# A change to a kernel

A Trainium2 kernel in raw Bass. Each change is traced through the code before it is run; then its result is given, and at the end why.

## The inputs

From the reference program:

~~~python
D_MODEL = 1024
BATCH = 1
SEQ = 2048
DEPTH = 2
CHUNK = 64
D_MIX = D_MODEL
HEAD_DIM = 64
ATT_WIDTH = D_MIX // 2
ATT_HEADS = ATT_WIDTH // HEAD_DIM
ATT_KV_HEADS = ATT_HEADS // 4
ATT_GROUP = ATT_HEADS // ATT_KV_HEADS
KV_WIDTH = ATT_KV_HEADS * HEAD_DIM
WINDOW = 128
WINDOW_CHUNKS = WINDOW // CHUNK
POOL_WIDTH = D_MIX // 4
POOL_WINDOWS = (2, 4, 8, 16)
POOL_GROUPS = len(POOL_WINDOWS)
POOL_GROUP_DIM = POOL_WIDTH // POOL_GROUPS
RET_WIDTH = D_MIX // 4
RET_HEADS = RET_WIDTH // HEAD_DIM
ROPE_BASE = 10000.0
IN_SIZES = (ATT_WIDTH, KV_WIDTH, KV_WIDTH, POOL_WIDTH, RET_WIDTH, RET_WIDTH, RET_WIDTH, RET_WIDTH)
D_IN = sum(IN_SIZES)
IN_SPLITS = [int(s) for s in np.cumsum(IN_SIZES)[:-1]]
N_EXPERTS = 32
N_EXPERT_GROUPS = 8
EXPERTS_PER_GROUP = N_EXPERTS // N_EXPERT_GROUPS
TOP_K = 2
D_EXPERT = D_MODEL // 2
EPS = 1e-6
kernel_name = "hybrid_swa_pool_retention_grouped_moe"
_drawn_inputs = setup_inputs
def setup_inputs(seed: int = 0) -> dict:
    key = jax.random.key(seed)
    ks = jax.random.split(key, 16)
    f32 = jnp.float32
    n = lambda k, shape, sc: jax.random.normal(k, shape, f32) * sc
    return {
        "x": n(ks[0], (BATCH, SEQ, D_MODEL), 1.0),
        "norm_mix": 1.0 + n(ks[1], (DEPTH, D_MODEL), 0.1),
        "w_in": n(ks[2], (DEPTH, D_MODEL, D_IN), D_MODEL ** -0.5),
        "q_norm": 1.0 + n(ks[3], (DEPTH, HEAD_DIM), 0.1),
        "k_norm": 1.0 + n(ks[4], (DEPTH, HEAD_DIM), 0.1),
        "sinks": n(ks[5], (DEPTH, ATT_HEADS), 0.5),
        "pool_w": n(ks[6], (DEPTH, POOL_GROUPS, POOL_GROUP_DIM, POOL_GROUP_DIM), POOL_GROUP_DIM ** -0.5),
        "pool_scale": 1.0 + n(ks[7], (DEPTH, POOL_WIDTH), 0.1),
        "w_out": n(ks[8], (DEPTH, D_MIX, D_MODEL), 0.5 * D_MIX ** -0.5),
        "norm_ffn": 1.0 + n(ks[9], (DEPTH, D_MODEL), 0.1),
        "router_w": n(ks[10], (D_MODEL, N_EXPERTS), D_MODEL ** -0.5),
        "router_b": n(ks[11], (N_EXPERTS,), 0.01),
        "w_gate": n(ks[12], (DEPTH, N_EXPERTS, D_MODEL, D_EXPERT), D_MODEL ** -0.5),
        "w_up": n(ks[13], (DEPTH, N_EXPERTS, D_MODEL, D_EXPERT), D_MODEL ** -0.5),
        "w_down": n(ks[14], (DEPTH, N_EXPERTS, D_EXPERT, D_MODEL), 0.5 * D_EXPERT ** -0.5),
    }
def setup_inputs(seed=0):
    import zlib
    import numpy as np
    out = dict(_drawn_inputs(seed))
    spreads = {}
    factors = {'sinks': 6.636}
    for name, (base, spread) in spreads.items():
        noise = np.random.default_rng([zlib.crc32(name.encode()), seed]).standard_normal(out[name].shape)
        drawn = base * np.exp(spread * noise) if base else spread * noise
        out[name] = __import__('jax').numpy.asarray(drawn.astype(out[name].dtype))
    for name, factor in factors.items():
        out[name] = (out[name] * factor).astype(out[name].dtype)
    return out
~~~

## The kernel

This version passes the check below. Parts that the changes do not touch are left out, as marked.

~~~python
from contextlib import ExitStack
import numpy as np
import concourse.bass as bass
from concourse import mybir
P = 128
SEQ, D, DEPTH = 2048, 1024, 2
TILES = SEQ // P
DC = D // P
DIN = 2048
HD = 64
QW, KVW, UW, RW = 512, 128, 256, 256
Q0, K0, V0 = 0, QW, QW + KVW
U0 = V0 + KVW
RQ0 = U0 + UW
RV0, RG0 = RQ0 + 2 * RW, RQ0 + 3 * RW
NE, DE = 32, 512
FC = DE // P
NT = 168
WIDTHS = (NT,) * 6 + (160,) * 2 + (155,) * 2 + (150,) * 3 + (140,) * 3 + (135,) * 8 + (P,) * 8
GROUPS = tuple(-(-w // 32) for w in WIDTHS)
TURN_GROUPS = sum(GROUPS)
LANE_GROUPS = tuple(sum(GROUPS[b::2]) for b in range(2))
GMAX = max(GROUPS)
PIECE = D // 4
ROUNDS = -(-SEQ // NT)
STRIDE = ROUNDS * NT
PADS = 512
EPS = 1e-6
BIG = 1e30
FIRST = 4096
ARENA = 25016
WINDOWS = (2, 4, 8, 16)
F32 = mybir.dt.float32
I32 = mybir.dt.int32
U32 = mybir.dt.uint32
ALU = mybir.AluOpType
ACT = mybir.ActivationFunctionType
X = mybir.AxisListType.X
CONSTS = {}
# ... lines 40 to 46 left out
NCONST = _at
def constant_arrays():
    c = np.zeros((P, NCONST), np.float64)
    def put(name, a):
        at, n = CONSTS[name]
        c[:, at:at + n] = np.asarray(a, np.float64).reshape(P, n)
# ... lines 53 to 72 left out
    put("rev8", np.tile(8 - np.arange(8), (P, 1)))
    put("rev32", np.tile(32 - np.arange(32), (P, 1)))
    put("slot0", np.tile(STRIDE * np.arange(NE), (P, 1)))
    put("thr", np.tile(np.arange(ROUNDS), (P, 1)))
    put("keys", np.tile(32 - np.arange(32) + FIRST * 32 * (np.arange(32) == 0), (P, 1)))
    put("place32", np.tile(np.arange(32), (P, 1)))
    put("per_width", np.tile(1.0 / np.array(WIDTHS), (P, 1)))
    put("offset", np.tile((1.015 + FIRST * (np.arange(32) == 0)) / np.array(WIDTHS), (P, 1)))
    put("token", i)
    put("quarter", np.tile(i // 32, (1, GMAX)))
# ... lines 83 to 85 left out
    at = (np.arange(SEQ) % P + 1)[:, None]
    scale = np.concatenate([gamma[None] ** at, gamma[None] ** -at * HD ** -0.5], 1)
# ... lines 88 to 90 left out
    return {"consts": c.astype(np.float32), "rot": rot.reshape(SEQ, 512).astype(np.float32),
            "pads": pads}
def by_quarters(a, axis):
    n = a.ndim - axis - 1
    a = a.reshape(a.shape[:axis] + (4, DC, 32) + a.shape[axis + 1:])
    return a.swapaxes(axis + 1, axis + 2).reshape(a.shape[:axis] + (D,) + a.shape[a.ndim - n:])
def by_chunks(a):
    return a.reshape(a.shape[:-1] + (4, DC, 32)).swapaxes(-3, -2).reshape(a.shape)
# ... lines 99 to 112 left out
def program(nc, x, small, w_in, w_out, w_gate, w_up, w_down, consts_d, rot_d, pads_d, out):
    hrows = nc.dram_tensor("hrows", (SEQ + PADS, D), F32).ap()
    table = nc.dram_tensor("table", (NE * STRIDE, 2), I32).ap()
    hpieces, opieces = (t.rearrange("t (a c) -> (t a) c", a=4) for t in (hrows, out))
    with ExitStack() as ctx:
        def sb(name, cols, dt=F32):
            return ctx.enter_context(nc.sbuf_tensor(name, [P, cols], dt))
        def sem(name):
            return ctx.enter_context(nc.semaphore(name))
        bank = [ctx.enter_context(nc.psum_tensor(f"bank{i}", [P, 512], F32)) for i in range(8)]
        bA, bB, bC, bD, bE, bF, bIP0, bIP1 = bank
        bIP = [bIP0, bIP1]
        cst = sb("cst", NCONST)
        def const(name, p0=0, p1=P):
            at, n = CONSTS[name]
            return cst[p0:p1, at:at + n]
        ident, before, ones, causal = (const(n) for n in ("ident", "before", "ones", "causal"))
        pool_cur = const("pool_cur").rearrange("p (g n) -> p g n", g=4)
        pool_first = const("pool_first").rearrange("p (g n) -> p g n", g=4)
        pool_prev = const("pool_prev").rearrange("p (g n) -> p g n", g=4)
        wts = sb("wts", 24576)
        win = wts[:, 0:16384].rearrange("p (n d c) -> p n d c", n=4, d=DC)
        wout = wts[:, 16384:24576].rearrange("p (d c) -> p d c", d=DC)
        wexp = wts[:, :].rearrange("p (b g n) -> p b g n", b=2, g=3)
        par = sb("par", 2 * DC + 2 + 8 + 256 + 2 + 256 + 32 + DC)
        gmix8, gffn = par[:, 0:8], par[:, 8:16]
        qg, kg, sink = par[:, 16:17], par[:, 17:18], par[:, 18:26]
        pw = par[:, 26:282].rearrange("p (j e) -> p j e", j=2)
        pscale = par[:, 282:284]
        rw = par[:, 284:540].rearrange("p (d e) -> p d e", d=DC)
        rb = par[:, 540:572]
        gffn8 = par[:, 572:580]
        qgs = sb("qgs", 1)
        base = sb("base", 32)
        rounds = sb("rounds", 1, I32)
        tab = sb("tab", NE * GMAX * 2, I32)[:, :].rearrange("p (i g c) -> p i g c", i=NE, g=GMAX)
        quarter = sb("quarter", GMAX, I32)
        order = sb("order", 32, I32)
        stat = sb("stat", 64)
        rf = [stat[:, 62 + k:63 + k] for k in range(2)]
        newton = sb("newton", 48)
        tok = sb("tok", 2)
        arena = sb("arena", ARENA)
        used = {"mix": 0, "moe": 0}
        def part(phase, n):
            at = used[phase]
            used[phase] = at + n
            assert used[phase] <= ARENA, used
            return arena[:, at:at + n]
        xf, xq = part("mix", D), part("mix", D)
        xr = [part("mix", D) for _ in range(2)]
# ... lines 164 to 189 left out
        r32, oh1, oh2, pick, slots, junk = (part("mix", 32) for _ in range(6))
        g2, g2n = part("mix", 16).rearrange("p (g k) -> p g k", g=8), part("mix", 16).rearrange("p (g k) -> p g k", g=8)
        g8 = [part("mix", 8) for _ in range(6)]
        slotf = part("mix", 2)
        sloti = [sb(f"sloti{b}", 2, I32) for b in range(2)]
        pay = [sb(f"pay{b}", 4, I32) for b in range(2)]
        xg, ysb = ([part("moe", GMAX * PIECE) for _ in range(2)] for _ in range(2))
        xT_all = [part("moe", DC * 32 * GMAX) for _ in range(2)]
        sgm_all, hTm_all = (part("moe", FC * NT) for _ in range(2))
        piece = part("moe", NE * GMAX).bitcast(I32).rearrange("p (i g) -> p i g", i=NE)
        consts_full, pad_rows = sem("consts_full"), sem("pad_rows")
        par_full, wout_full = sem("par_full"), sem("wout_full")
        win_full = [sem(f"win_full{n}") for n in range(4)]
        xr_full, rt_full = ([sem(f"{n}_full{b}") for b in range(2)] for n in ("xr", "rt"))
        xf_full, xq_full, xq_turned = sem("xf_full"), sem("xq_full"), sem("xq_turned")
        x_stored, h_stored, table_clear = sem("x_stored"), sem("h_stored"), sem("table_clear")
        w_full = [[sem(f"w_full{g}{b}") for b in range(2)] for g in range(3)]
        tab_full = [sem(f"tab_full{b}") for b in range(2)]
        slots_written, added = sem("slots_written"), sem("added")
        gathered = [sem(f"gathered{b}") for b in range(2)]
        sumsq_f, rf_ready, hT_ready = sem("sumsq_f"), sem("rf_ready"), sem("hT_ready")
        proj_psum, proj_ready = sem("proj_psum"), sem("proj_ready")
        qk_ready, rope_ready, pe_qkrT = sem("qk_ready"), sem("rope_ready"), sem("pe_qkrT")
        qkT_ready, rT_ready, pe_scores = sem("qkT_ready"), sem("rT_ready"), sem("pe_scores")
        neg_max, exp_done, probs_ready = sem("neg_max"), sem("exp_done"), sem("probs_ready")
        inner_ready, pe_h2T, h2T_ready, pe_router = sem("inner_ready"), sem("pe_h2T"), sem("h2T_ready"), sem("pe_router")
        pe_ykv, kvd_read, ysq_ready, z_ready = sem("pe_ykv"), sem("kvd_read"), sem("ysq_ready"), sem("z_ready")
        exp_gate, silu_ready, yc_ready = sem("exp_gate"), sem("silu_ready"), sem("yc_ready")
        pe_pT, pT_ready, pe_lin, pool_ready = sem("pe_pT"), sem("pT_ready"), sem("pe_lin"), sem("pool_ready")
        pe_ycT, ycT_ready, pe_pv, attn_ready = sem("pe_ycT"), sem("ycT_ready"), sem("pe_pv"), sem("attn_ready")
# ... lines 220 to 229 left out
        x_turned, xT_ready = sem("x_turned"), sem("xT_ready")
        y_turned, y_scaled = sem("y_turned"), sem("y_scaled")
# ... lines 232 to 234 left out
        def gu_at(f, k, w):
            n = 2 * f + k
            return (bC, bD, bE)[n // 3][:, (n % 3) * w:(n % 3) * w + w]
        def at_width(tile, w):
            n = tile.shape[1] // NT
            return tile[:, 0:n * w].rearrange("p (n w) -> p n w", w=w)
        def xT_at(b, w):
            return xT_all[b].rearrange("p (n w) -> p n w", n=DC)[:, :, 0:w]
        def windows(tile, at, n, stride, w):
            g = -(-w // 32)
            step = w // g
            first = tile[:, at:at + 32]
            return bass.AP(first.tensor, first.offset, [first.ap[0], [stride, n], [step, g], [1, 32]])
        def groups_to(i):
            return sum(GROUPS[:i])
        def lane_groups_to(i):
            return sum(GROUPS[i % 2:i + 1:2])
        def wait_alone(e, s, value):
            e.wait_ge(s, value)
            e.sem_inc(passed, 1)
        def steps(e, run):
            run(0, 0, True, False, False)
            run(1, 1, True, True, False)
            with e.Fori(0, (TILES - 4) // 2) as i:
                run(i * 2 + 2, 0, True, True, True)
                run(i * 2 + 3, 1, True, True, True)
            run(TILES - 2, 0, True, True, True)
            run(TILES - 1, 1, True, True, True)
            run(TILES, 0, False, True, True)
            run(TILES + 1, 1, False, False, True)
        def has_next(s):
            return not isinstance(s, int) or s < TILES - 1
        def experts(run):
            for i in range(NE):
                run(i, i // 2, i % 2, WIDTHS[i])
        def half_count(l, s, b):
            if isinstance(s, int):
                return l * (TILES // 2 * 16) + (s // 2 + 1) * 16
            return l * (TILES // 2 * 16) + s * 8 + (16 if b == 0 else 8)
        def read_rounds(e, l):
            wait_alone(e, rounds_ready, l + 1)
            return e.value_load(rounds[0:1, 0:1], min_val=1, max_val=ROUNDS)
        def rows(t):
            return bass.ds(t * P, P)
        @block.sync
        def _(e):
# ... lines 281 to 283 left out
            with e.Fori(0, DEPTH) as l:
                h0 = e.snap(halves)
                def load_x(dst, full, t):
                    with e.If(l == 0):
                        e.dma_start(dst, x[rows(t), :]).then_inc(full, 16)
                    with e.Else():
                        e.dma_start(dst, out[rows(t), :]).then_inc(full, 16)
                def load_par():
                    e.dma_start(par[:, :], small[bass.ds(l, 1)].rearrange("o p n -> p (o n)")).then_inc(par_full, 16)
                def load_pieces(t):
                    with e.If(l == 0):
                        for a in range(4):
                            e.dma_start(xq[32 * a:32 * a + 32, :].rearrange("p (g c) -> p g c", g=4),
                                        x[rows(t), PIECE * a:PIECE * a + PIECE].rearrange("(g s) c -> s g c", g=4)).then_inc(xq_full, 16)
                    with e.Else():
                        for a in range(4):
                            e.dma_start(xq[32 * a:32 * a + 32, :].rearrange("p (g c) -> p g c", g=4),
                                        out[rows(t), PIECE * a:PIECE * a + PIECE].rearrange("(g s) c -> s g c", g=4)).then_inc(xq_full, 16)
                with e.If(l == 0):
                    load_pieces(0)
# ... lines 304 to 315 left out
                def rest():
                    e.dma_start(win[:, 3], w_in[bass.ds(l, 1), :, 1536:2048].rearrange(
                        "o (p d) c -> p (o d) c", p=P)).then_inc(win_full[3], 16)
                    e.dma_start(wout[:, :, :], w_out[bass.ds(l, 1)].rearrange(
                        "o (d p) c -> p (o d) c", p=P)).then_inc(wout_full, 16)
                    with e.If(l == 0):
                        wait_alone(e, x_adds, 1)
                        for k in range(PADS // P):
                            e.dma_start(hrows[SEQ + k * P:SEQ + (k + 1) * P, :], h2n).then_inc(pad_rows, 16)
                            e.dma_start(out[SEQ + k * P:SEQ + (k + 1) * P, :], h2n).then_inc(pad_rows, 16)
                    e.dma_start(table.rearrange("(p n) k -> p (n k)", p=P),
                                pads_d.rearrange("(p n) k -> p (n k)", p=P)).then_inc(table_clear, 16)
                def step(s, b, front, back, tail):
                    t0 = l * TILES + s
                    if tail:
                        wait_alone(e, h2n_ready, t0 - 1)
                        e.dma_start(hrows[rows(s - 2), :], h2n).then_inc(h_stored, 16)
                    if isinstance(s, int) and s == TILES:
                        wait_alone(e, proj_psum, (l + 1) * TILES * 4)
# ... lines 335 to 350 left out
                    if back:
                        wait_alone(e, x_new, t0 * 2)
                        e.dma_start(out[rows(s - 1), :], xr[1 - b]).then_inc(x_stored, 16)
                def load_weights(i, b, n=None):
                    for g in range(2):
                        for k, w in enumerate((w_gate, w_up)):
                            src = w[bass.ds(l, 1), bass.ds(i, 1), :, :].rearrange("o u (p d) f -> p (o u d) f", d=DC)
                            e.dma_start(wexp[:, b, g, k * 2048:(k + 1) * 2048].rearrange("p (d f) -> p d f", d=4),
                                        src[:, 4 * g:4 * g + 4, :]).then_inc(w_full[g][b], 16)
                    if n is not None:
                        wait_alone(e, down_done, n + 1)
                    for k in range(2):
                        src = w_down[bass.ds(l, 1), bass.ds(i, 1), k * 256:(k + 1) * 256, :]
                        e.dma_start(wexp[:, b, 2, k * 2048:(k + 1) * 2048].rearrange("p (f c) -> p f c", f=2),
                                    src.rearrange("o u (f p) c -> p (o u f) c", p=P)).then_inc(w_full[2][b], 16)
                steps(e, step)
                R = read_rounds(e, l)
                wait_alone(e, slots_written, (l + 1) * TILES * 32)
                with e.Fori(0, R) as r:
                    h = e.snap(halves)
                    wait_alone(e, x_adds, h * 2 + 1)
                    def expert(i, half, b, w):
                        n = h * 2 + i
                        index = i if i == 0 else e.value_load(order[0:1, i:i + 1], min_val=0, max_val=NE - 1)
                        slot = e.snap(index * STRIDE + r * w)
                        wait_alone(e, gu_done, n * 2 + 2)
                        g = GROUPS[i]
                        for a in range(4):
                            e.dma_start(tab[32 * a:32 * a + w // g, i, 0:g, :], table[bass.ds(slot, w), :].rearrange(
                                "(g s) c -> s g c", g=g)).then_inc(tab_full[b], 16)
                        if i == 0:
                            with e.If(r > 0):
                                wait_alone(e, down_done, n + 1)
                                load_weights(i, b)
                            wait_alone(e, x_turned, h * 2 + 1)
                        else:
                            load_weights(index, b, n)
                    experts(expert)
                    e.reg_add(halves, halves, NE // 2)
            wait_alone(e, x_adds, e.snap(halves) * 2 + 1)
            e.wait_ge(x_stored, DEPTH * TILES * 16)
            e.wait_ge(h_stored, DEPTH * TILES * 16)
# ... lines 393 to 395 left out
        def _(e):
            e.memset(h2n, 0.0)
            for k in range(2):
                e.memset(v0w[k], 0.0)
                e.memset(upv[k], 0.0)
            e.memset(kTr, 0.0)
            e.drain().then_inc(x_adds, 1)
            e.wait_ge(consts_full, 16)
            e.memset(tab, 0)
            e.tensor_copy(quarter[:, :], const("quarter"))
            e.drain()
            e.tensor_copy(tab[:, :, :, 0], const("spare").unsqueeze(1).to_broadcast([P, NE, GMAX]))
            e.drain()
            halves = e.alloc_register("pool_halves")
            e.reg_mov(halves, 0)
            turns = e.alloc_register("pool_turns")
            e.reg_mov(turns, 0)
            with e.Fori(0, DEPTH) as l:
                def step(s, b, front, back, tail):
# ... lines 415 to 447 left out
                    if tail:
                        wait_alone(e, slots_ready, t0 - 1)
                        for k in range(2):
                            e.indirect_dma_start(
                                table, bass.IndirectOffsetOnAxis(ap=sloti[b][:, k:k + 1].bitcast(U32), axis=0),
                                pay[b][:, 2 * k:2 * k + 2], None).then_inc(slots_written, 16)
                        wait_alone(e, slots_written, (t0 - 1) * 32)
                        e.nop().then_inc(slots_free, 1)
                steps(e, step)
                R = read_rounds(e, l)
                wait_alone(e, h_stored, (l + 1) * TILES * 16)
                wait_alone(e, x_stored, (l + 1) * TILES * 16)
                e.wait_ge(pad_rows, PADS // P * 32)
                with e.Fori(0, R):
                    h = e.snap(halves)
                    turn = e.snap(turns)
                    def gather(i, b, w):
                        wait_alone(e, tab_full[b], h * 64 + (i // 2 + 1) * 64)
                        e.tensor_tensor(piece[:, i, 0:GROUPS[i]], tab[:, i, 0:GROUPS[i], 0], quarter[:, 0:GROUPS[i]], ALU.add)
                        e.drain()
                        if i >= 2:
                            wait_alone(e, x_turned, h * 2 + i - 1)
                        for g in range(GROUPS[i]):
                            e.indirect_dma_start(xg[b][:, g * PIECE:(g + 1) * PIECE], None, hpieces, bass.IndirectOffsetOnAxis(
                                ap=piece[:, i, g:g + 1].bitcast(U32), axis=0)).then_inc(gathered[b], 16)
                    def add(i, b, w):
                        for g in range(GROUPS[i]):
                            wait_alone(e, y_scaled, turn * TURN_GROUPS + groups_to(i) + g + 1)
                            e.indirect_dma_start(opieces, bass.IndirectOffsetOnAxis(
                                ap=piece[:, i, g:g + 1].bitcast(U32), axis=0), ysb[b][:, g * PIECE:(g + 1) * PIECE], None,
                                compute_op=ALU.add).then_inc(added, 16)
                        wait_alone(e, added, (turn * TURN_GROUPS + groups_to(i + 1)) * 16)
                        e.nop().then_inc(x_adds, 1)
                    def expert(i, half, b, w):
                        gather(i, b, w)
                        if i >= 2:
                            add(i - 2, b, WIDTHS[i - 2])
                    experts(expert)
                    for i in (NE - 2, NE - 1):
                        add(i, i % 2, WIDTHS[i])
                    e.reg_add(halves, halves, NE // 2)
                    e.reg_add(turns, turns, 1)
        @block.scalar
        def _(e):
# ... lines 492 to 496 left out
            with e.Fori(0, DEPTH) as l:
                e.wait_ge(par_full, (l + 1) * 16)
                def sumsq_front(s, b):
                    e.wait_ge(xf_full, (l * TILES + s + 1) * 16)
                    a(squares, xf, ACT.Square, accum_out=stat[:, 0:1]).then_inc(sumsq_f, 1)
                sumsq_front(0, 0)
                def step(s, b, front, back, tail):
                    t0 = l * TILES + s
                    o = 1 - b
                    if back:
# ... lines 507 to 510 left out
                        a(kTr[:, :, :, o], bD[:, 0:256].rearrange("p (g c n) -> p g c n", g=2, c=2), ACT.Copy,
                          scale=kg).then_inc(qkT_ready, 1)
                        e.wait_ge(proj_ready, t0 * 4)
                        a(eg, proj[o][:, RG0:RG0 + RW], ACT.Exp, scale=-1.0).then_inc(exp_gate, 1)
                    if front:
                        if has_next(s):
# ... lines 517 to 519 left out
                        e.wait_ge(proj_psum, t0 * 4 + 1)
                        a(proj[b][:, 0:512], bIP0[:, :], ACT.Copy, scale=rf[b]).then_inc(proj_ready, 1)
                    if back:
                        e.wait_ge(neg_max, t0)
# ... lines 524 to 529 left out
                    if front:
                        e.wait_ge(proj_psum, t0 * 4 + 2)
                        a(proj[b][:, 512:1024], bIP1[:, :], ACT.Copy, scale=rf[b]).then_inc(proj_ready, 1)
                    if tail:
                        e.wait_ge(pe_parts, t0 - 1)
                        a(logits4, bA[:, 0:P], ACT.Copy).then_inc(parts_read, 1)
                        e.wait_ge(h2n_ready, t0 - 1)
                        e.wait_ge(pe_router, t0 - 1)
                        a(es, bA[:, 256:288], ACT.Exp, scale=stat[:, 1:2]).then_inc(exp_router, 1)
                    if back:
                        e.wait_ge(pe_ykv, t0)
# ... lines 541 to 543 left out
                    if front:
                        e.wait_ge(proj_psum, t0 * 4 + 3)
                        a(proj[b][:, 1024:1536], bIP0[:, :], ACT.Copy, scale=rf[b]).then_inc(proj_ready, 1)
                    if back:
                        e.wait_ge(pe_pT, t0)
# ... lines 549 to 552 left out
                        for j in range(2):
                            a(mixT[:, 4 + j], bB[:, j * P:(j + 1) * P], ACT.Copy, scale=pscale[:, j:j + 1])
                        e.drain().then_inc(pool_ready, 1)
                    if front:
                        e.wait_ge(proj_psum, t0 * 4 + 4)
                        a(proj[b][:, 1536:2048], bIP1[:, :], ACT.Copy, scale=rf[b]).then_inc(proj_ready, 1)
                    if back:
                        e.wait_ge(pe_pv, t0)
                        a(mixT[:, 0:4].rearrange("p j n -> p (j n)"), bF[:, :], ACT.Copy).then_inc(attn_ready, 1)
                        e.wait_ge(x_new, t0 * 2)
                        a(squares, xr[o], ACT.Square, accum_out=stat[:, 4:5]).then_inc(sumsq_2, 1)
                steps(e, step)
                R = read_rounds(e, l)
                with e.Fori(0, R):
                    h = e.snap(halves)
                    turn = e.snap(turns)
                    def y_scale(i, b):
                        e.wait_ge(y_turned, h * 2 + i + 2)
                        for g in range(GROUPS[i]):
                            y = ysb[b][:, g * PIECE:(g + 1) * PIECE]
                            a(y, y, ACT.Copy, scale=tab[:, i, g, 1:2].bitcast(F32)).then_inc(y_scaled, 1)
                    def expert(i, half, b, w):
                        n = h * 2 + i
                        sgm = at_width(sgm_all, w)
                        if i > 0:
                            y_scale(i - 1, 1 - b)
                        e.wait_ge(gu_done, n * 2 + 5)
                        a(sgm[:, 0:2], bC[:, 0:3 * w].rearrange("p (k n) -> p k n", n=w)[:, 0::2], ACT.Silu).then_inc(silu_done, 1)
                        a(sgm[:, 2], gu_at(2, 0, w), ACT.Silu).then_inc(silu_done, 1)
                        e.wait_ge(gu_done, n * 2 + 6)
                        a(sgm[:, 3], gu_at(3, 0, w), ACT.Silu).then_inc(silu_done, 1)
                    experts(expert)
                    y_scale(NE - 1, 1)
                    e.reg_add(halves, halves, NE // 2)
                    e.reg_add(turns, turns, 1)
        @block.vector
        def _(e):
# ... lines 590 to 593 left out
            e.nop().then_inc(down_done, 2)
            e.nop().then_inc(y_turned, 1)
            halves = e.alloc_register("dve_halves")
            e.reg_mov(halves, 0)
            turns = e.alloc_register("dve_turns")
            e.reg_mov(turns, 0)
            def rstd(dst, src, n):
                w = dst.shape[1]
                val, y, t = newton[:, 0:w], newton[:, 16:16 + w], newton[:, 32:32 + w]
# ... lines 603 to 608 left out
                for k in range(3):
# ... lines 610 to 614 left out
                    e.drain()
            def bc(ap, shape):
                return ap.to_broadcast(shape)
            def norm_front(l, s, b):
                e.wait_ge(sumsq_f, l * TILES + s + 1)
                rstd(rf[b], stat[:, 0:1], D)
                e.nop().then_inc(rf_ready, 1)
            e.wait_ge(consts_full, 16)
            with e.Fori(0, DEPTH) as l:
# ... lines 624 to 628 left out
                def xT_of(s):
                    e.wait_ge(xq_full, (l * TILES + s + 1) * 64)
                    v.transpose(xT.rearrange("p d (g n) -> p g d n", g=4), xq)
                    e.drain().then_inc(xq_turned, 1)
                def hT_of(s):
                    v.tensor_tensor(hT, xT, bc(gmix8.unsqueeze(2), [P, DC, P]), ALU.mult).then_inc(hT_ready, 1)
                e.wait_ge(x_adds, e.snap(halves) * 2 + 1)
                xT_of(0)
                hT_of(0)
                norm_front(l, 0, 0)
                def norm_2(s, o):
                    t0 = l * TILES + s
                    e.wait_ge(sumsq_2, t0)
                    rstd(stat[:, 5:6], stat[:, 4:5], D)
                    v.tensor_scalar(stat[:, 1:2], stat[:, 5:6], -1.0, None, ALU.mult)
                    if isinstance(s, int) and s == 1:
                        e.wait_ge(pad_rows, PADS // P * 32)
                    else:
                        e.wait_ge(h_stored, (t0 - 1) * 16)
                    v.tensor_scalar(h2n, xr[o], stat[:, 5:6], None, ALU.mult).then_inc(h2n_ready, 1)
                def step(s, b, front, back, tail):
                    t0 = l * TILES + s
# ... lines 651 to 682 left out
                    if back:
# ... lines 684 to 694 left out
                        v.tensor_tensor(pr.rearrange("p a g n -> p (a g) n"), pr.rearrange("p a g n -> p (a g) n"),
                                        bc(stat[:, 24:32].unsqueeze(2), [P, 8, P]), ALU.mult).then_inc(probs_ready, 1)
                    if front and has_next(s):
                        norm_front(l, s + 1, o)
# ... lines 699 to 750 left out
                def first_of(vals, width, top, hot, rev):
                    v.tensor_reduce(top, vals, X, ALU.max)
                    e.drain()
                    v.scalar_tensor_tensor(out=r32[:, 0:width], in0=vals, scalar=top, in1=rev, op0=ALU.is_equal, op1=ALU.mult)
                    e.drain()
                    v.tensor_reduce(top, r32[:, 0:width], X, ALU.max)
                    e.drain()
                    v.tensor_scalar(hot, rev, top, None, ALU.is_equal)
                    e.drain()
# ... lines 760 to 841 left out
                e.drain()
                v.tensor_scalar(junk[:, 0:ROUNDS], const("thr"), count[:, 0:1], None, ALU.is_lt)
                e.drain()
                v.tensor_reduce(count[:, 1:2], junk[:, 0:ROUNDS], X, ALU.add)
                e.drain()
                v.tensor_copy(rounds[:, :], count[:, 1:2]).then_inc(rounds_ready, 1)
                R = read_rounds(e, l)
                with e.Fori(0, R):
                    h = e.snap(halves)
                    turn = e.snap(turns)
                    def x_in(i, n, b, w):
                        xT = xT_at(b, w)
                        e.wait_ge(gathered[b], (turn * LANE_GROUPS[b] + lane_groups_to(i)) * 16)
                        if i >= 2:
                            e.wait_ge(gu_done, n * 2 + 2)
                        step = w // GROUPS[i]
                        for g in range(GROUPS[i]):
                            x_piece = xg[b][:, g * PIECE:(g + 1) * PIECE]
                            v.transpose(windows(xT_all[b], g * step, DC, 32 * GMAX, 32), x_piece)
                            e.drain()
                        e.nop().then_inc(x_turned, 1)
                        v.tensor_tensor(xT, xT, bc(gffn8.unsqueeze(2), [P, DC, w]), ALU.mult).then_inc(xT_ready, 1)
                    def y_turn(i, n, b, w):
                        e.wait_ge(down_done, n + 3)
                        if i >= 2:
                            e.wait_ge(x_adds, n)
                        g = GROUPS[i]
                        for k, bk in enumerate((bF, bIP0, bIP1)):
                            m = 3 if k < 2 else 2
                            y = ysb[b][:, 0:g * PIECE].rearrange("p (g d r) -> p d g r", g=g, d=DC)
                            v.transpose(y[:, 3 * k:3 * k + m], windows(bk, 0, m, w, w))
                        e.drain().then_inc(y_turned, 1)
                    x_in(0, h * 2, 0, WIDTHS[0])
                    def expert(i, half, b, w):
                        n = h * 2 + i
                        sgm, hTm = at_width(sgm_all, w), at_width(hTm_all, w)
                        if i >= 1:
                            y_turn(i - 1, n - 1, 1 - b, WIDTHS[i - 1])
                        if i < NE - 1:
                            x_in(i + 1, n + 1, 1 - b, WIDTHS[i + 1])
                        e.wait_ge(silu_done, n * 3 + 1)
                        v.tensor_tensor(hTm[:, 0], sgm[:, 0], gu_at(0, 1, w), ALU.mult).then_inc(hid_ready, 1)
                        e.wait_ge(silu_done, n * 3 + 2)
                        v.tensor_tensor(hTm[:, 1:3], sgm[:, 1:3], bD[:, 0:3 * w].rearrange("p (k n) -> p k n", n=w)[:, 0::2],
                                        ALU.mult).then_inc(hid_ready, 1)
                        e.wait_ge(silu_done, n * 3 + 3)
                        v.tensor_tensor(hTm[:, 3], sgm[:, 3], gu_at(3, 1, w), ALU.mult).then_inc(hid_ready, 1)
                    experts(expert)
                    y_turn(NE - 1, h * 2 + NE - 1, 1, WIDTHS[-1])
                    e.reg_add(halves, halves, NE // 2)
                    e.reg_add(turns, turns, 1)
        @block.tensor
        def _(e):
            halves = e.alloc_register("pe_halves")
            e.reg_mov(halves, 0)
            mm = nc.tensor.matmul
            def tr(dst, src, m=P):
                return nc.tensor.transpose(dst, src, ident[0:m, 0:m])
            e.wait_ge(consts_full, 16)
            with e.Fori(0, DEPTH) as l:
                e.wait_ge(y_turned, e.snap(halves) * 2 + 1)
                e.wait_ge(par_full, (l + 1) * 16)
                def step(s, b, front, back, tail):
                    t0 = l * TILES + s
                    o = 1 - b
                    first = isinstance(s, int) and s == 1
                    def chunk(n, part=(0, DC)):
                        if not front:
                            return
                        if part[0] == 0:
                            if n == 0:
# ... lines 913 to 922 left out
                    def y_at(a, j):
                        return (bE, bF)[a][:, 256 + 64 * j:320 + 64 * j]
                    def rank(t0):
                        e.wait_ge(picks_ready, t0 - 1)
                        mm(bE[:, 384:416], before, pick, start=True, stop=True)
                        mm(bE[:, 416:448], ones, pick, start=True, stop=True).then_inc(pe_rank, 1)
                    if not front:
                        e.wait_ge(rank_read, t0 - 1)
# ... lines 931 to 987 left out
                    if tail:
                        e.wait_ge(parts_read, t0 - 1)
                        mm(bA[:, 256:288], logits4, const("fold"), start=True, stop=True).then_inc(pe_router, 1)
                    if back:
                        u = proj[o][:, U0:U0 + UW]
# ... lines 993 to 1046 left out
                    if back:
                        e.wait_ge(wout_full, (l + 1) * 16)
                        e.wait_ge(pool_ready, t0)
                        for k in range(2):
                            if front:
                                e.wait_ge(proj_ready, t0 * 4 + 3 + k)
                            elif k == 0:
                                e.wait_ge(x_new, (t0 - 2) * 2 + 2)
                            for n, d in enumerate((4, 5, 0, 1, 2, 3, 6, 7)):
                                if n == 2 and k == 0:
                                    e.wait_ge(attn_ready, t0)
                                if n == 6 and k == 0:
                                    e.wait_ge(ycT_ready, t0)
                                i = mm(bIP[k][:, :], mixT[:, d], wout[:, d, 512 * k:512 * k + 512], start=(n == 0), stop=(n == DC - 1))
                            i.then_inc(pe_oproj, 1)
                            if k == 0 and tail:
                                rank(t0)
                steps(e, step)
                e.wait_ge(keys_ready, l + 1)
                mm(bB[:, 0:64], ones, hot_keys[:, :], start=True, stop=True).then_inc(pe_order, 1)
                R = read_rounds(e, l)
                e.wait_ge(x_new, (l + 1) * TILES * 2)
                wait_alone(e, rank_read, (l + 1) * TILES + 1)
                with e.Fori(0, R):
                    h = e.snap(halves)
                    def hidden(b, f, k, d, w):
                        xT = xT_at(b, w)
                        lhs = wexp[:, b, d // 4, k * 2048 + d % 4 * 512 + f * P:k * 2048 + d % 4 * 512 + f * P + P]
                        start = d == 0 and k == 0 and f != 1
                        return mm(gu_at(f, k, w), lhs, xT[:, d, 0:w], start=start, stop=(d == DC - 1), skip_group_check=True)
                    def expert(i, half, b, w):
                        n = h * 2 + i
                        hTm = at_width(hTm_all, w)
                        e.wait_ge(xT_ready, n + 1)
                        wait_alone(e, w_full[0][b], (h + half + 1) * 32)
                        for d in range(4):
                            for k in range(2):
                                for f in range(FC):
                                    hidden(b, f, k, d, w)
                        wait_alone(e, w_full[1][b], (h + half + 1) * 32)
                        for f in range(FC):
                            for k in range(2):
                                for d in range(4, DC):
                                    j = hidden(b, f, k, d, w)
                            if f >= 2:
                                j.then_inc(gu_done, 1)
                        e.wait_ge(y_turned, n + 1)
                        wait_alone(e, w_full[2][b], (h + half + 1) * 32)
                        for f in range(FC):
                            if f != 2:
                                wait_alone(e, hid_ready, n * 3 + (1, 2, 2, 3)[f])
                            for d in range(DC):
                                lhs = wexp[:, b, 2, f * D + d * P:f * D + d * P + P]
                                dst = (bF, bIP0, bIP1)[d // 3][:, (d % 3) * w:(d % 3) * w + w]
                                j = mm(dst, lhs, hTm[:, f, 0:w], start=(f == 0 and d % 3 == 0), stop=(f == FC - 1), skip_group_check=True)
                        j.then_inc(down_done, 1)
                    experts(expert)
                    e.reg_add(halves, halves, NE // 2)
_SMALL = ["norm_mix", "norm_ffn", "q_norm", "k_norm", "sinks", "pool_w", "pool_scale", "router_w", "router_b"]
def kernel(**inputs):
    import concourse.bacc as bacc
    from concourse.bass_utils import run_bass_kernel_spmd
    nc = bacc.Bacc("TRN2", target_bir_lowering=False, num_devices=1)
    inputs = {name: np.ascontiguousarray(a) for name, a in inputs.items()}
    arrays = {"x": inputs["x"].reshape(SEQ, D), "small": small_parameters(*(inputs[n] for n in _SMALL))}
    arrays["w_in"], arrays["w_out"] = by_quarters(inputs["w_in"], 1), inputs["w_out"]
    arrays.update((name, by_quarters(inputs[name], 2)) for name in ("w_gate", "w_up"))
    arrays["w_down"] = by_chunks(inputs["w_down"])
    arrays.update(constant_arrays())
    arrays = {f"in_{name}": a for name, a in arrays.items()}
    args = [nc.dram_tensor(name, a.shape, mybir.dt.from_np(a.dtype), kind="ExternalInput").ap()
            for name, a in arrays.items()]
    out = nc.dram_tensor("out", (SEQ + PADS, D), F32, kind="ExternalOutput").ap()
    program(nc, *args, out)
    r = run_bass_kernel_spmd(nc, [arrays], core_ids=[0]).results[0]["out"]
    return r[:SEQ].reshape(1, SEQ, D)
~~~

## The check

Each version is built for the chip and then run in the instruction-level simulator with its race detector on. The run must end, and the outputs must be finite and agree with the reference within bounds. A version can fail by a data race, a semaphore race, a deadlock, NaN or inf, wrong values, a read of memory that it has not written, or a refusal by the build. The simulator fills memory that was never written with NaN and refuses most reads of bytes that still belong to an earlier tile.

## Change 1, to the kernel above

~~~diff
--- before.py
+++ after.py
@@ -19,7 +19,9 @@
 WIDTHS = (NT,) * 6 + (160,) * 2 + (155,) * 2 + (150,) * 3 + (140,) * 3 + (135,) * 8 + (P,) * 8
 GROUPS = tuple(-(-w // 32) for w in WIDTHS)
 TURN_GROUPS = sum(GROUPS)
-LANE_GROUPS = tuple(sum(GROUPS[b::2]) for b in range(2))
+GATHERS = (0,) + GROUPS[1:]
+LANE_GATHERS = tuple(sum(GATHERS[b::2]) for b in range(2))
+REST = WIDTHS[0] - P
 GMAX = max(GROUPS)
 PIECE = D // 4
 ROUNDS = -(-SEQ // NT)
@@ -147,6 +149,8 @@
         rounds = sb("rounds", 1, I32)
         tab = sb("tab", NE * GMAX * 2, I32)[:, :].rearrange("p (i g c) -> p i g c", i=NE, g=GMAX)
         quarter = sb("quarter", GMAX, I32)
+        tab0 = sb("tab0", 4, I32)[:, :].rearrange("p (k c) -> p k c", k=2)
+        row0 = sb("row0", 2, I32)
         order = sb("order", 32, I32)
         stat = sb("stat", 64)
         rf = [stat[:, 62 + k:63 + k] for k in range(2)]
@@ -196,6 +200,7 @@
         xg, ysb = ([part("moe", GMAX * PIECE) for _ in range(2)] for _ in range(2))
         xT_all = [part("moe", DC * 32 * GMAX) for _ in range(2)]
         sgm_all, hTm_all = (part("moe", FC * NT) for _ in range(2))
+        rows0 = [xg[0][:, 0:D], ysb[0][0:REST, 0:D]]
         piece = part("moe", NE * GMAX).bitcast(I32).rearrange("p (i g) -> p i g", i=NE)
         consts_full, pad_rows = sem("consts_full"), sem("pad_rows")
         par_full, wout_full = sem("par_full"), sem("wout_full")
@@ -207,6 +212,8 @@
         tab_full = [sem(f"tab_full{b}") for b in range(2)]
         slots_written, added = sem("slots_written"), sem("added")
         gathered = [sem(f"gathered{b}") for b in range(2)]
+        tab0_in, tabq_in, rows0_in = sem("tab0_in"), sem("tabq_in"), [sem(f"rows0_in{k}") for k in range(2)]
+        pe_rows0, xT_part = sem("pe_rows0"), sem("xT_part")
         sumsq_f, rf_ready, hT_ready = sem("sumsq_f"), sem("rf_ready"), sem("hT_ready")
         proj_psum, proj_ready = sem("proj_psum"), sem("proj_ready")
         qk_ready, rope_ready, pe_qkrT = sem("qk_ready"), sem("rope_ready"), sem("pe_qkrT")
@@ -247,8 +254,8 @@
             return bass.AP(first.tensor, first.offset, [first.ap[0], [stride, n], [step, g], [1, 32]])
         def groups_to(i):
             return sum(GROUPS[:i])
-        def lane_groups_to(i):
-            return sum(GROUPS[i % 2:i + 1:2])
+        def lane_gathers_to(i):
+            return sum(GATHERS[i % 2:i + 1:2])
         def wait_alone(e, s, value):
             e.wait_ge(s, value)
             e.sem_inc(passed, 1)
@@ -375,9 +382,12 @@
                         slot = e.snap(index * STRIDE + r * w)
                         wait_alone(e, gu_done, n * 2 + 2)
                         g = GROUPS[i]
+                        if i == 0:
+                            e.dma_start(tab0[:, 0], table[bass.ds(slot, P), :]).then_inc(tab0_in, 16)
+                            e.dma_start(tab0[0:REST, 1], table[bass.ds(slot + P, REST), :]).then_inc(tab0_in, 16)
                         for a in range(4):
                             e.dma_start(tab[32 * a:32 * a + w // g, i, 0:g, :], table[bass.ds(slot, w), :].rearrange(
-                                "(g s) c -> s g c", g=g)).then_inc(tab_full[b], 16)
+                                "(g s) c -> s g c", g=g)).then_inc(tab_full[b] if i else tabq_in, 16)
                         if i == 0:
                             with e.If(r > 0):
                                 wait_alone(e, down_done, n + 1)
@@ -402,6 +412,7 @@
             e.drain().then_inc(x_adds, 1)
             e.wait_ge(consts_full, 16)
             e.memset(tab, 0)
+            e.memset(tab0, 0)
             e.tensor_copy(quarter[:, :], const("quarter"))
             e.drain()
             e.tensor_copy(tab[:, :, :, 0], const("spare").unsqueeze(1).to_broadcast([P, NE, GMAX]))
@@ -461,13 +472,25 @@
                 with e.Fori(0, R):
                     h = e.snap(halves)
                     turn = e.snap(turns)
+                    def gather_rows(turn):
+                        wait_alone(e, tab0_in, turn * 32 + 32)
+                        e.tensor_scalar(row0[:, :], tab0[:, :, 0], 0.25, None, ALU.mult)
+                        e.drain()
+                        for k, n in enumerate((P, REST)):
+                            e.indirect_dma_start(rows0[k], None, hrows, bass.IndirectOffsetOnAxis(
+                                ap=row0[0:n, k:k + 1].bitcast(U32), axis=0)).then_inc(rows0_in[k], 16)
                     def gather(i, b, w):
-                        wait_alone(e, tab_full[b], h * 64 + (i // 2 + 1) * 64)
+                        if i == 0:
+                            gather_rows(turn)
+                        if i == 0:
+                            wait_alone(e, tabq_in, turn * 64 + 64)
+                        else:
+                            wait_alone(e, tab_full[b], turn * (NE // 2 - 1 + b) * 64 + (i // 2 + b) * 64)
                         e.tensor_tensor(piece[:, i, 0:GROUPS[i]], tab[:, i, 0:GROUPS[i], 0], quarter[:, 0:GROUPS[i]], ALU.add)
                         e.drain()
                         if i >= 2:
                             wait_alone(e, x_turned, h * 2 + i - 1)
-                        for g in range(GROUPS[i]):
+                        for g in range(GATHERS[i]):
                             e.indirect_dma_start(xg[b][:, g * PIECE:(g + 1) * PIECE], None, hpieces, bass.IndirectOffsetOnAxis(
                                 ap=piece[:, i, g:g + 1].bitcast(U32), axis=0)).then_inc(gathered[b], 16)
                     def add(i, b, w):
@@ -566,6 +589,11 @@
                 with e.Fori(0, R):
                     h = e.snap(halves)
                     turn = e.snap(turns)
+                    w0 = WIDTHS[0]
+                    e.wait_ge(pe_rows0, turn + 1)
+                    for d in range(4, DC):
+                        a(xT_at(0, w0)[:, d, 0:P], bB[:, (d - 4) * P:(d - 3) * P], ACT.Copy, scale=gffn8[:, d:d + 1])
+                    e.drain().then_inc(xT_part, 1)
                     def y_scale(i, b):
                         e.wait_ge(y_turned, h * 2 + i + 2)
                         for g in range(GROUPS[i]):
@@ -851,7 +879,7 @@
                     turn = e.snap(turns)
                     def x_in(i, n, b, w):
                         xT = xT_at(b, w)
-                        e.wait_ge(gathered[b], (turn * LANE_GROUPS[b] + lane_groups_to(i)) * 16)
+                        e.wait_ge(gathered[b], (turn * LANE_GATHERS[b] + lane_gathers_to(i)) * 16)
                         if i >= 2:
                             e.wait_ge(gu_done, n * 2 + 2)
                         step = w // GROUPS[i]
@@ -871,7 +899,13 @@
                             y = ysb[b][:, 0:g * PIECE].rearrange("p (g d r) -> p d g r", g=g, d=DC)
                             v.transpose(y[:, 3 * k:3 * k + m], windows(bk, 0, m, w, w))
                         e.drain().then_inc(y_turned, 1)
-                    x_in(0, h * 2, 0, WIDTHS[0])
+                    xT0 = xT_at(0, WIDTHS[0])
+                    e.wait_ge(pe_rows0, turn + 1)
+                    v.tensor_tensor(xT0[:, 0:4, 0:P], bA[:, :].rearrange("p (d n) -> p d n", d=4),
+                                    bc(gffn8[:, 0:4].unsqueeze(2), [P, 4, P]), ALU.mult)
+                    v.tensor_tensor(xT0[:, :, P:], bF[:, 0:DC * REST].rearrange("p (d n) -> p d n", d=DC),
+                                    bc(gffn8.unsqueeze(2), [P, DC, REST]), ALU.mult).then_inc(xT_ready, 1)
+                    e.drain().then_inc(x_turned, 1)
                     def expert(i, half, b, w):
                         n = h * 2 + i
                         sgm, hTm = at_width(sgm_all, w), at_width(hTm_all, w)
@@ -894,6 +928,8 @@
         def _(e):
             halves = e.alloc_register("pe_halves")
             e.reg_mov(halves, 0)
+            turns = e.alloc_register("pe_turns")
+            e.reg_mov(turns, 0)
             mm = nc.tensor.matmul
             def tr(dst, src, m=P):
                 return nc.tensor.transpose(dst, src, ident[0:m, 0:m])
@@ -1069,6 +1105,16 @@
                 wait_alone(e, rank_read, (l + 1) * TILES + 1)
                 with e.Fori(0, R):
                     h = e.snap(halves)
+                    turn = e.snap(turns)
+                    e.wait_ge(y_turned, h * 2 + 1)
+                    for k, n in enumerate((P, REST)):
+                        wait_alone(e, rows0_in[k], turn * 16 + 16)
+                        for d in range(DC):
+                            dst = (bA, bB)[d // 4][:, d % 4 * P:d % 4 * P + P] if k == 0 else bF[:, d * REST:(d + 1) * REST]
+                            for a in range(4):
+                                at = a * PIECE + d * 32
+                                j = mm(dst[32 * a:32 * a + 32], rows0[k][:, at:at + 32], ident[0:n, 0:n], start=True, stop=True)
+                    j.then_inc(pe_rows0, 1)
                     def hidden(b, f, k, d, w):
                         xT = xT_at(b, w)
                         lhs = wexp[:, b, d // 4, k * 2048 + d % 4 * 512 + f * P:k * 2048 + d % 4 * 512 + f * P + P]
@@ -1078,6 +1124,8 @@
                         n = h * 2 + i
                         hTm = at_width(hTm_all, w)
                         e.wait_ge(xT_ready, n + 1)
+                        if i == 0:
+                            wait_alone(e, xT_part, turn + 1)
                         wait_alone(e, w_full[0][b], (h + half + 1) * 32)
                         for d in range(4):
                             for k in range(2):
@@ -1102,6 +1150,7 @@
                         j.then_inc(down_done, 1)
                     experts(expert)
                     e.reg_add(halves, halves, NE // 2)
+                    e.reg_add(turns, turns, 1)
 _SMALL = ["norm_mix", "norm_ffn", "q_norm", "k_norm", "sinks", "pool_w", "pool_scale", "router_w", "router_b"]
 def kernel(**inputs):
     import concourse.bacc as bacc
~~~

### Trace

1. Hunks in order.
- Constants: `GATHERS` has 0 for expert 0. `LANE_GATHERS` replaces `LANE_GROUPS`. `REST` = 168-128 = 40.
- SBUF: `tab0` (4 int32) and `row0` (2 int32) per partition.
- Views: `rows0` = `xg[0][:, 0:1024]` and `ysb[0][0:40, 0:1024]`.
- Six semaphores: `tab0_in`, `tabq_in`, two `rows0_in`, `pe_rows0`, `xT_part`.
- Sync: two loads into `tab0`; expert 0's four `tab` loads now count on `tabq_in`.
- Pool: memset of `tab0`; `gather_rows`; new `tab_full` arithmetic; no piece gathers for expert 0.
- Scalar: copies bB into xT chunks 4..7, columns 0..127.
- Vector: `x_in(0)` becomes two multiplies from bA and bF, then a drain.
- Tensor: 64 identity matmuls into bA, bB and bF; a wait on `xT_part`; a `turns` register.

2. Layout. In the old path, piece row 4t+a sits on partition 32a+s, and 32x32 transposes give xT[32a+c, d, j] = h[token j, 256a+32d+c]. The new path is `mm(dst[32a:32a+32], rows0[k][:, at:at+32], ident[0:n,0:n])` with `at = a*PIECE + d*32`. It gives out[c, j] = h[j, 256a+32d+c] on partitions 32a+c, which is identical. Column order: the old group g, step 28, placed table[slot+28g+s] at column 28g+s. The new loads put table[slot+0..127] and table[slot+128..167] at columns 0..127 and 128..167. `y_scale` and `add` still use the old `tab` and `piece` in that same order.

3. Is `row0 = tab0 * 0.25` a token? `piece = tab + quarter`, with quarter = partition//32, indexes `hpieces`, whose row is 4t+a. Stored values must therefore be 4t, and a quarter of that is exact in fp32. Spare entries have to name pad rows of `hrows`, which are zeroed from `h2n` and waited for on `pad_rows`. The pad contents in constant_arrays are left out. An identity matmul would spread a NaN through 0*NaN, but all 128 and all 40 rows are gathered from written rows, so nothing unwritten enters.

4. Semaphore counts. `tab0_in` gains 32 per turn and is waited at turn*32+32. `tabq_in` gains 64 and is waited at turn*64+64. For `tab_full[0]`: i=2 waits 64, i=30 waits 15*64, and the per-turn factor is NE//2-1+0 = 15. For `tab_full[1]`: i=1 waits 64, i=31 waits 16*64, factor 16. `gathered[0]` counts experts 2,4,..,30, with i=2 waiting 16*6; lane 1 is unchanged. `x_turned` still rises once per expert.

5. Can two experts' loads mix on one `tab_full` lane? Expert i+2's load waits for `gu_done` at (n+2)*2+2 = n*2+6, the last hidden increment of expert i. For i≥1 that follows the gather which already passed its `tab_full` wait. Across turns, sync holds at `x_adds` h*2+1, so `tab0_in` and `tabq_in` are also consumed before they grow again.

6. `tab[:, 0]` ordering, the less obvious chain: pool issues the row gathers before waiting on `tabq_in`, so could scalar's `y_scale(0)` read `tab[:, 0, g, 1:2]` unordered with its load? `y_scale(0)` waits `y_turned` for expert 0. Vector runs `x_in(1)` inside `expert(0)`, before `y_turn(0)`, and `x_in(1)` waits `gathered[1]`. Pool issues that gather after the `tabq_in` wait in its own program. The chain load, pool, gather, vector, scalar is complete.

7. Arena on the first trip. moe offsets: xg at 0..3071, ysb[0] at 3072..4607. mix offsets: xf 0, xq 1024, xr[0] 2048, xr[1] 3072..4095. So `rows0[1]` lands early on xr[1], which tile 15 uses. Its readers include scalar's Square (`sumsq_2`), vector's `h2n` multiply (`h2n_ready`, then `h_stored`) and the store (`x_stored`). Pool waits for all `h_stored` and `x_stored` before the turn loop, so the overlay is free.

8. Reuse in later turns. Before turn 1, pool has passed `added` for expert 30, so ysb[0] is no longer being read. Vector's `x_in(30)` precedes the `y_turned` that leads to `y_scaled` for expert 31, so xg[0] is free too. Within a turn, expert 2's gather into xg[0] waits `x_turned` h*2+1, raised only after vector saw `pe_rows0`. `y_turn(0)` writes ysb[0] after that same wait. `row0` is rewritten only after its old gathers landed, through the same chain.

9. PSUM. bA and bB belong to no expert matmul. On the first turn PE has passed `read_rounds`: vector raises `rounds_ready` after the `pe_order` work, and no printed scalar instruction after `steps` reads a bank before its own `read_rounds`. Scalar's late bA read feeds the routing that precedes `rounds_ready`; those vector lines are partly left out. bF: PE waits `y_turned` h*2+1, which at turn 1 is 33 = 1+32, so `y_turn(31)` has drained. Afterwards, vector's bA and bF reads finish at `xT_ready` and scalar's bB reads at `xT_part`, and expert 0 on PE waits for both before its down-projection touches bF.

10. Does one `xT_ready` cover both vector multiplies? The Trainium skill's PSUM page describes the VectorE queue as strict FIFO, and the passing `norm_2` signals its earlier `stat[:, 1:2]` write through the later `h2n_ready`. The writes are disjoint: vector takes chunks 0..3 at 0..127 and all chunks at 128..167; scalar takes chunks 4..7 at 0..127. Old readers of xT_all[0] (expert 30) are earlier on PE than the matmul that raises `pe_rows0`. The next writer, `x_in(2)`, waits `gu_done` of expert 0, which follows `xT_part`.

11. Operand legality. Outputs start at partitions 0, 32, 64, 96 with 32 columns of weights; the skill's TensorE page allows column tiles exactly there. Both row tiles start at partition 0. bF needs 8*40 = 320 of 512 words; bA and bB are filled 4*128. Every matmul has start and stop, so clearing a bank's bits disturbs no accumulation. Each vector multiply has one PSUM input. Pool touches only SBUF and DRAM.

12. Deadlock? Turn start: sync issues `tab0` and `tab` loads, pool gathers, PE transposes, vector and scalar fill xT, and vector raises `x_turned`. Only then does sync go on to expert 1. The first row gathers need nothing from expert 1. PE's `y_turned` wait needs only the previous turn's vector work. No cycle.

13. Space: `tab0` and `row0` add 24 bytes before padding. The constant widths are partly left out, so the total cannot be formed; the growth is small. Table bounds: the largest r is 12, 12*168+168 = 2184 = STRIDE. `memset(tab0)` precedes the drain that comes before pool's slot scatters, which sync waits for through `slots_written`.

14. Weighing: no fault follows from the printed lines. The riskiest new access is the row gather into ysb[0] over xr[1], closed by `wait_alone(e, x_stored, ...)` together with `h_stored`. Remaining doubt lies in the left-out spare constants, SBUF headroom and unseen bank readers. The forecast is a pass.

Verdict before the run: it passes the check (chance of passing: 83 in 100).

### Result

The version passed the check.

## Why change 1 passed

A near version failed with a semaphore race:

~~~text
SemaphoreRace: SP (I-762) increments semaphore 124:tab_full0 from 64 to 80 and is not ordered after Pool (I-2684)'s wait for it >= 64, which can be met by SP (I-670) (incremented it to 16), SP (I-671) (incremented it to 32), SP (I-672) (incremented it to 48), SP (I-673) (incremented it to 64) and also by SP (I-671) (incremented it to 32), SP (I-672) (incremented it to 48), SP (I-673) (incremented it to 64) and this update: on hardware the wait may pass after either.
~~~

From that version to this one:

~~~diff
--- before.py
+++ after.py
@@ -213,5 +213,5 @@
         slots_written, added = sem("slots_written"), sem("added")
         gathered = [sem(f"gathered{b}") for b in range(2)]
-        tab0_in, rows0_in = sem("tab0_in"), [sem(f"rows0_in{k}") for k in range(2)]
+        tab0_in, tabq_in, rows0_in = sem("tab0_in"), sem("tabq_in"), [sem(f"rows0_in{k}") for k in range(2)]
         pe_rows0, xT_part = sem("pe_rows0"), sem("xT_part")
         sumsq_f, rf_ready, hT_ready = sem("sumsq_f"), sem("rf_ready"), sem("hT_ready")
@@ -388,5 +388,5 @@
                         for a in range(4):
                             e.dma_start(tab[32 * a:32 * a + w // g, i, 0:g, :], table[bass.ds(slot, w), :].rearrange(
-                                "(g s) c -> s g c", g=g)).then_inc(tab_full[b], 16)
+                                "(g s) c -> s g c", g=g)).then_inc(tab_full[b] if i else tabq_in, 16)
                         if i == 0:
                             with e.If(r > 0):
@@ -483,5 +483,8 @@
                         if i == 0:
                             gather_rows(turn)
-                        wait_alone(e, tab_full[b], h * 64 + (i // 2 + 1) * 64)
+                        if i == 0:
+                            wait_alone(e, tabq_in, turn * 64 + 64)
+                        else:
+                            wait_alone(e, tab_full[b], turn * (NE // 2 - 1 + b) * 64 + (i // 2 + b) * 64)
                         e.tensor_tensor(piece[:, i, 0:GROUPS[i]], tab[:, i, 0:GROUPS[i], 0], quarter[:, 0:GROUPS[i]], ALU.add)
                         e.drain()
@@ -1106,5 +1109,5 @@
                     e.wait_ge(y_turned, h * 2 + 1)
                     for k, n in enumerate((P, REST)):
-                        e.wait_ge(rows0_in[k], turn * 16 + 16)
+                        wait_alone(e, rows0_in[k], turn * 16 + 16)
                         for d in range(DC):
                             dst = (bA, bB)[d // 4][:, d % 4 * P:d % 4 * P + P] if k == 0 else bF[:, d * REST:(d + 1) * REST]
~~~

The near version broke at the count for expert 0's four `tab` loads. SP issues expert 2's loads once `gu_done` reaches expert 0's last hidden increment. In the kernel before the change that ordered them after Pool's `tab_full` wait: Pool waited, gathered, `x_in(0)` waited on `gathered[0]`, and PE waited on `xT_ready`.

The change feeds expert 0 through `tab0`, and `gather_rows(turn)` is issued before Pool's wait for the four loads. PE can then finish expert 0's hidden matmuls while Pool has not yet passed that wait.

In the near version both experts counted on `tab_full[0]`. The message shows this: the wait for >= 64 can be met by I-670 to I-673, or by I-671 to I-673 plus I-762's step from 64 to 80, which is expert 2's first `tab` load, the next increment of that semaphore in SP's program. One expert 0 load could then be missing.

Here `.then_inc(tab_full[b] if i else tabq_in, 16)` gives expert 0 its own count, and `wait_alone(e, tabq_in, turn * 64 + 64)` consumes it. The next turn's increments come after SP's `x_adds` wait. From expert 1 on, each expert's gathers still follow its `tab_full` wait, so the old chain holds. The deciding rule is the message's: a wait must not be reachable by differing sets of unordered increments. The Trainium skill's DMA page gives the same warning for DMAs in flight sharing a semaphore.

The trace in hindsight. The forecast was right. Steps 4 and 5 decided it: 64 per turn on `tabq_in`, factors 15 and 16 on the two `tab_full` lanes, and the bound "For i≥1" on the chain through the gather. Recounted, these hold. 

Step 5 did not spell out that expert 0 had lost the old chain, and step 14 named the row gather over `xr[1]` as the riskiest access instead. Step 3 (spare entries and stored row form), step 9 (routing reads of bA) and step 13 (SBUF total) rested partly on left-out lines. For these inputs under the simulator, the result settles the pad rows, the space and the unseen bank readers. A run on a chip: not run.

To carry over. When a new path lets a consumer run ahead of a wait that used to precede it, check whether later loads released by that consumer increment the same semaphore as that wait; here expert 0's loads got their own.
